# A change to a kernel

A Trainium2 kernel in raw Bass. Each change is traced through the code before it is run; then its result is given, and at the end why.

## The inputs

From the reference program:

~~~python
D_MODEL = 1024
BATCH = 1
SEQ = 1024
DEPTH = 1
MEM_LEN = 256
EXPAND = 2
D_MIX = EXPAND * D_MODEL
GLA_HEADS = 4
GLA_HEAD_K = 128
GLA_HEAD_V = 256
GLA_KEY_WIDTH = GLA_HEADS * GLA_HEAD_K
GLA_VAL_WIDTH = GLA_HEADS * GLA_HEAD_V
GLA_LOWRANK = 16
GLA_GATE_TAU = 16.0
HGRN_HEADS = 4
HGRN_HEAD_DIM = 128
HGRN_WIDTH = HGRN_HEADS * HGRN_HEAD_DIM
LB_FLOOR = 1e-30
XATTN_HEADS = 4
XATTN_HEAD_DIM = 128
XATTN_WIDTH = XATTN_HEADS * XATTN_HEAD_DIM
SPLIT_SIZES = (GLA_KEY_WIDTH, GLA_KEY_WIDTH, GLA_VAL_WIDTH, GLA_LOWRANK,
               HGRN_WIDTH, HGRN_WIDTH, HGRN_WIDTH,
               XATTN_WIDTH,
               D_MIX)
D_IN_PROJ = 6160
CHUNK = 16
NORM_EPS = 1e-6
GRID_W = 64
CTX_LEN = 256
N_MIXERS = 2
N_CONV_LAYERS = (DEPTH + N_MIXERS - 1) // N_MIXERS
N_DELTA_LAYERS = DEPTH // N_MIXERS
CONV_WIDTH = 31
DN_HEADS = 8
DN_HEAD_DIM = D_MODEL // DN_HEADS
DN_SHORT_CONV = 5
DN_CHUNK = 64
N_DIRS = 2
DN_QKV = 3 * D_MODEL
FFN_HIDDEN = 4 * D_MODEL
EPS = 1e-6
def setup_inputs(seed=0):
    out = dict(first_inputs(seed))
    for name, value in second_inputs(seed + 1).items():
        if name != "x":
            out[name + "_2"] = value
    return out
def setup_inputs(seed=0):
    import zlib
    import numpy as np
    out = dict(_drawn_inputs(seed))
    spreads = {}
    factors = {'gla_b_gate': 3.319,
     'norm1_g_2': 8.0,
     'norm2_g_2': 17.492,
     'final_g_2': 19.491,
     'conv_b_pw1_2': 8.0,
     'conv_b_dw_2': 8.0,
     'conv_ln_g_2': 23.051,
     'conv_ln_b_2': 23.63,
     'conv_b_pw2_2': 40.894}
    for name, (base, spread) in spreads.items():
        noise = np.random.default_rng([zlib.crc32(name.encode()), seed]).standard_normal(out[name].shape)
        drawn = base * np.exp(spread * noise) if base else spread * noise
        out[name] = __import__('jax').numpy.asarray(drawn.astype(out[name].dtype))
    for name, factor in factors.items():
        out[name] = (out[name] * factor).astype(out[name].dtype)
    return out
~~~

## The kernel

This version passes the check below. Parts that the changes do not touch are left out, as marked.

~~~python
from contextlib import ExitStack
import numpy as np
import concourse.bass as bass
from concourse import mybir
F32 = mybir.dt.float32
F32R = mybir.dt.float32r
U8 = mybir.dt.uint8
ALU = mybir.AluOpType
ACT = mybir.ActivationFunctionType
AXX = mybir.AxisListType.X
T = 1024
D = 1024
NT = T // 128
KT = D // 128
EPS = 1e-6
SCALE = 128.0 ** -0.5
FLOOR = 1e-30
SEG = 64
NSEG = T // SEG
TAPS = 31
PAD = TAPS // 2
SEGP = SEG + 2 * PAD
NG = 4
GT = 4
HG = 8
NW = 4
# ... lines 27 to 33 stand in the diff
        ("w_dw", 8 * TAPS), ("b_dw", 8), ("ln_g", 8), ("ln_b", 8), ("b_pw2", 8)]
VOFF, _o = {}, 0
for _n, _c in VECS:
    VOFF[_n] = _o
# ... lines 38 to 78 left out
class Queue:
    def __init__(self, sem):
        self.sem, self.ops = sem, []
    def __call__(self, fn, *waits):
        ws = list(flat(waits))
# ... lines 84 to 89 left out
    def dma(self, chan, fn, *waits):
        ws = list(flat(waits))
# ... lines 92 to 96 left out
        self.ops.append((op, chan.sem))
        return Dma(chan.sem, chan.count)
    def number(self):
        n = 0
        for op, sem in self.ops:
            if sem is None and op.needed:
                n += 1
            op.count = n
    def emit(self, eng):
        seen = {}
        for op, dsem in self.ops:
# ... lines 108 to 113 left out
            if dsem is not None:
# ... lines 115 to 122 left out
        self.items, self.n, self.free = items, 0, [None] * len(items)
    def take(self):
        i = self.n % len(self.items)
        self.n += 1
        return i, self.items[i], self.free[i]
def build_program(nc, wall, wmod, xT, memT, vecs, gup, ident_d, masks_d, out, oscr):
    es = ExitStack()
    with es:
# ... lines 131 to 133 left out
        def at(name, cols, dt, off):
            assert off + cols * size[dt] <= END, (name, off + cols * size[dt] - END)
            return nc.alloc_sbuf_tensor_at(name, [128, cols], dt, offset=off)
        def take(name, cols, dt=F32):
            o = base[0]
            base[0] += (cols * size[dt] + 31) // 32 * 32
            return at(name, cols, dt, o)
        hb0 = base[0]
# ... lines 142 to 146 left out
        ident = take("ident", 128)
        ones = take("ones", 128)
        masks = take("masks", 7 * 256, U8)
        vec = take("vec", NV)
        small = take("small", 176)
# ... lines 152 to 155 left out
        K4 = 4096
        BANKS = [es.enter_context(nc.psum_tensor(f"B{i}", [128, 512], F32))[:, :] for i in range(8)]
        def sem(name):
            return es.enter_context(nc.semaphore(name))
        PE, AC, DV, PO, SP = (Queue(sem(f"s_{n}")) for n in ("pe", "act", "dve", "pool", "sp"))
        G, S, O = Ring(BANKS[0:3]), Ring(BANKS[3:6]), Ring(BANKS[6:8])
        def chan(name):
            return Chan(sem(name))
        def vcol(name, i=0):
            o = VOFF[name] + i
            return vec[:, o:o + 1]
# ... lines 167 to 169 left out
        def copy(o, i, *w, scale=None):
            if scale is None:
                return AC(lambda e: e.activation(o, i, ACT.Copy), *w)
            return AC(lambda e: e.activation(o, i, ACT.Copy, scale=scale), *w)
        def act(o, i, f, *w, **kw):
            return AC(lambda e: e.activation(o, i, f, **kw), *w)
        def tt(o, a, b, op, *w, q=None):
            return (q or DV)(lambda e: e.tensor_tensor(o, a, b, op), *w)
        def ts(o, a, s1, s2, op0, op1, *w, q=None):
            if s2 is None:
                return (q or DV)(lambda e: e.tensor_scalar(o, a, s1, None, op0), *w)
            return (q or DV)(lambda e: e.tensor_scalar(o, a, s1, s2, op0, op1), *w)
        def stt(o, a, s, b, op0, op1, *w):
            return DV(lambda e: e.scalar_tensor_tensor(out=o, in0=a, scalar=s, in1=b, op0=op0, op1=op1), *w)
        def mm(o, l, r, st, sp, *w, skip=False):
            return PE(lambda e: e.matmul(o, l, r, start=st, stop=sp, skip_group_check=skip), *w)
# ... lines 186 to 190 left out
        mhalf = small[:, 0:8]
        t_mh = PO(lambda e: e.memset(mhalf, -0.5))
        raw_ch = [chan(f"d_raw{i}") for i in range(NW)]
        n_units = len(UNITS)
        load_tok, split_tok, done_tok = {}, {}, {}
        hi_by = [AC]
        at_unit = [0]
        def u_split():
            q = len(split_tok)
            while len(load_tok) <= q:
                u_load()
            s = slice(q % NW * 1024, q % NW * 1024 + 1024)
            raw, hi, lo = RAW[:, s], WH[:, s], WL[:, s]
            if hi_by[0] is AC:
                th = copy(hi, raw, load_tok[q], done_tok.get(q - NW))
            else:
                th = ts(hi, raw, 1.0, 0.0, ALU.mult, ALU.add, load_tok[q], done_tok.get(q - NW), q=PO)
            tl = tt(lo, raw, hi.bitcast(F32), ALU.subtract, load_tok[q], th, q=PO)
            split_tok[q] = (hi, lo, th, tl)
            now["pool"] += 2.3
# ... lines 211 to 228 left out
        bg, bg2 = [], []
        credit = [0.0]
        rate = [0.5]
        turn = [0]
        def tick(us):
            credit[0] += rate[0] * us
            while credit[0] >= 1.0 and (bg or bg2):
                credit[0] -= 1.0
                step()
            if not (bg or bg2):
                credit[0] = min(credit[0], 1.0)
            now["pe"] += us
            for lane in lanes:
                while lanes[lane] and now[lane] < now["pe"] + AHEAD:
# ... lines 243 to 256 stand in the diff
        def step():
            turn[0] += 1
            lane = bg2 if (bg2 and turn[0] % 2) or not bg else bg
            step_in(lane)
        def step_in(lane):
            try:
                next(lane[0])
            except StopIteration:
                lane.pop(0)
        def drain(upto=0):
            while len(bg) > upto:
                step()
            while bg2 and not upto:
                step_in(bg2)
        PASS = 0.2133
        def gemm(outs, w, wt, rhs, rt, nk):
            hi, lo, th, tl = w
# ... lines 274 to 283 left out
        hbt = {}
        def hb(part, k, h=None):
            o = part * 8 * T + k * T
            return HB[:, o:o + T] if h is None else HB[:, o + h * 512:o + h * 512 + 512]
        def hb_tok(part, k, h):
# ... lines 289 to 298 left out
        def project(kind, evac, before=None):
# ... lines 300 to 314 left out
        def cut(x, h):
            return x[:, h * 512:(h + 1) * 512]
# ... lines 317 to 326 left out
        def by_halves(units, rhs, rt, nk, evac, between=None, outer=False):
            got = [u_get(*kind) for kind, _ in units]
            for h in range(2):
                if outer:
                    bs = [B.take() for _ in got]
                    toks = gemm_units([w for j, *w in got], [(h, bank, free) for i, bank, free in bs], unit_k, rhs, rt, nk)
                    for (j, *w), (kind, tiles), (i, bank, free), tok in zip(got, units, bs, toks):
                        B.free[i] = evac(tiles[0][0], h, bank, tok)
                        if h:
                            u_done(j, tok)
                else:
                    for (j, *w), (kind, tiles) in zip(got, units):
                        for f, wt in tiles:
                            i, bank, free = B.take()
                            tok = gemm([(h, bank, free)], w, wt, rhs, rt, nk)[h]
                            B.free[i] = evac(f, h, bank, tok)
                        if h:
                            u_done(j, tok)
                if h == 0 and between:
                    between()
            return tok
        def sums(acc, tacc, tiles=range(NT), into=None, first=True, last=True):
            i, bank, free = into or S.take()
            for t in tiles:
                tok = mm(bank[:, t:t + 1], acc[:, t * 128:(t + 1) * 128], ones[:, 0:1],
                         first and (into is None or t == tiles[0]), last, tacc, t_ones, free, skip=True)
            return i, bank[:, tiles[0]:tiles[-1] + 1], tok
# ... lines 354 to 357 left out
        def spread(r, tr_, dg, take, *w):
            n = r.shape[1]
            td = tt(dg.rearrange("p (c n) -> p c n", c=n), ident[:, :].unsqueeze(1).to_broadcast([128, n, 128]),
                    r.unsqueeze(2).to_broadcast([128, n, 128]), ALU.mult, tr_, t_ident, *w)
            i, ps, free = take()
            for h in range(n // 4):
                tok = mm(ps[:, h * 512:h * 512 + 512], ones[:, :], dg[:, h * 512:h * 512 + 512], True, True,
                         td, t_ones, free)
            return i, ps, tok
# ... lines 367 to 394 left out
        sqf, ta = [None] * 4, [None, None]
# ... lines 396 to 488 left out
        S = Ring(BANKS[3:5])
        rate[0] = 0.8
        j0, *w0 = u_get("glr")
        j1, *w1 = u_get("gq", 0)
        got = [G.take(), G.take(), G.take(), O.take()]
# ... lines 494 to 514 left out
        G.free[2], O.free[0], O.free[1] = tq0[0], tq0[1], tk0[0]
        S_free = S.free
        S = Ring(BANKS[3:6])
        S.free = S_free + [tk0[1]]
# ... lines 519 to 710 left out
        def values(name, i, vslot):
            ja, *wa = u_get(name, i, 0)
            jb, *wb = u_get(name, i, 1)
            vb = VB[vslot]
            for hf in range(4):
                gi, ps, free = G.take()
                for tl_ in range(2):
                    t = 2 * hf + tl_
                    for k in range(8):
                        hi, lo, th, tl = wa if k < 4 else wb
                        for n, (a, b, tb) in enumerate(((0, hi, th), (1, hi, th), (0, lo, tl))):
                            tok = mm(ps[:, tl_ * 256:(tl_ + 1) * 256], hb(a, k)[:, t * 128:(t + 1) * 128],
                                     b[:, (k % 4) * 256:(k % 4 + 1) * 256], k == 0 and n == 0, k == 7 and n == 2,
                                     tb, hbt[k, 0][a], free)
                        tick(3 * PASS / 2)
                if hf == 3:
                    u_done(ja, tok)
                    u_done(jb, tok)
                for tl_ in range(2):
                    t = 2 * hf + tl_
                    tv = copy(vb[:, t * 256:(t + 1) * 256], ps[:, tl_ * 256:(tl_ + 1) * 256], tok, v_free[vslot], t_R,
                              scale=xr_r[:, t:t + 1])
                G.free[gi] = tv
            return tv
# ... lines 735 to 772 left out
        rate[0] = RATE[0]
        nset = 0
        for h in range(4):
# ... lines 776 to 790 left out
            else:
                project(("gq", h), keep(tqs, q_out), lambda: drain(1))
# ... lines 793 to 816 left out
        ex, pr, om, fl = (lbw[:, 4 * i:4 * i + 4] for i in range(4))
        t1 = tt(ex, lb_, lb_, ALU.subtract, t_vec)
        t1 = act(ex, ex, ACT.Exp, t1)
        t2 = DV(lambda e: e.reciprocal(pr, ex), t1)
        t2 = tt(pr, pr, ex, ALU.mult, t2)
        t2 = tt(ex, pr, pr, ALU.subtract, t2)
        t_fl = ts(fl, ex, FLOOR, None, ALU.max, None, t2)
        t_om = ts(om, ex, -1.0, 1.0, ALU.mult, ALU.add, t2)
        rate[0] = RATE[1]
        for pr_ in range(2):
            got = []
            for i in range(2):
# ... lines 829 to 838 left out
                project(("hq", h), h_out(q, tqs), lambda: drain(1 if i == 0 else 0))
# ... lines 840 to 855 left out
        rate[0] = RATE[2]
        for h in range(4):
# ... lines 858 to 863 left out
            project(("xq", h), xq_out, lambda: drain(1))
# ... lines 865 to 869 left out
        xo = x0 + K4
# ... lines 871 to 875 left out
        MACC = [at(f"MACC{i}", 512, F32, xo + 14 * K4 + i * 2048) for i in range(2)]
        MRAW = at("MODRAW", 1536, F32, xo + 14 * K4 + 4096)
        ga_free, oi_free = [p2_done] * 2, [p2_done] * 2
        mx_free = [p2_done] * 2 + [None] * 3
        oi_ch = [chan("d_oi0"), chan("d_oi1")]
        mx_tok = {}
        def after_cross():
            drain()
# ... lines 884 to 913 left out
        modcol = modv[:, 0:48]
        t_mod = {}
# ... lines 916 to 920 left out
        def mod_load(n):
            if n < 96:
                dst = MRAW[:, n % 3 * 512:n % 3 * 512 + 512]
                mod_tok[n] = SP.dma(mod_ch[n % 3], lambda e: e.dma_start(dst, wmod[n, :, :]), mod_free[n % 3])
        def mod_sum(last=1):
# ... lines 926 to 935 left out
            cs = slice(c * 4, c * 4 + 4)
            S.free[si] = t_mod[c] = tt(modcol[:, cs], bank[:, 0:4], vcols("b_mod", 48)[:, cs], ALU.add, tp)
            mod_st["acc"][c % 2] = tp
        def mods(count):
            mod_sum()
            for n in range(mod_st["n"], min(96, mod_st["n"] + count)):
                c, k = n // 8, n % 8
                src = MRAW[:, n % 3 * 512:n % 3 * 512 + 512]
                acc, old = MACC[c % 2], mod_st["acc"][c % 2]
                if k == 0:
                    t = ts(acc[:, :], src, sc[:, 0:1], None, ALU.mult, None, mod_tok[n], t_sc, old)
                else:
                    t = stt(acc[:, :], src, sc[:, k:k + 1], acc[:, :], ALU.mult, ALU.add, mod_tok[n], old)
                mod_st["acc"][c % 2] = mod_free[n % 3] = t
                mod_load(n + 3)
                if k == 7:
                    mod_st["done"] = (c, t, 0)
            mod_st["n"] = min(96, mod_st["n"] + count)
        x_tok = [None] * 8
        res = [RES[:, f * T:(f + 1) * T] for f in range(8)]
        def rh(f, h):
            return RES[:, f * T + h * 512:f * T + h * 512 + 512]
# ... lines 958 to 964 stand in the diff
            if t_acc[h] is None:
                t_acc[h] = act(acc[:, cs], rh(f, h), ACT.Square, *w, **kw)
                return
            i = sqn["n"] % len(sqn["buf"])
# ... lines 969 to 975 stand in the diff
        ACC2 = at("ACC2", 1024, F32, xo + 3 * K4)
        SQP = [at(f"SQP{i}", 512, F32, xo + i * 2048) for i in range(4)]
        sta, stb = [None, None], [None, None]
        def wo_rhs(g):
            return lambda part, k, h: MX[(4 * g + k) % NM_][part][:, h * 512:(h + 1) * 512]
        def wo_tok(g):
            return lambda part, k, h: mx_tok[4 * g + k, h][part]
# ... lines 983 to 988 stand in the diff
                return t
            return evac
        rate[0] = RATE[3]
        t_sc = act(sc, vcols("c", 8), ACT.Silu, t_vec)
# ... lines 993 to 998 left out
        mod_st["acc"] = [tail[0], tail[0]]
# ... lines 1000 to 1006 left out
        B = Ring(BANKS[0:6])
        B.free = G.free + S.free
        S = O
        R1, R2, RR, W1 = small[:, 80:88], small[:, 88:96], small[:, 96:104], small[:, 104:112]
        DG = at("DG", 1024, F32, xo + 14 * K4)
        TM = [at(f"TM{i}", 512, F32, xo + 6 * K4 + i * 2048) for i in range(4)]
        A1 = small[:, 112:120]
        tm_free, tm_n = [None] * 4, [0]
# ... lines 1015 to 1033 stand in the diff
            t1 = tt(hs(RR, h), hs(R1, h), hs(R1, h), ALU.mult, tr1)
            t2 = tt(hs(R2, h), hs(RR, h), ss2, ALU.mult, t1, tp2)
            S.free[si] = t2
            _, tr2 = inv_root(hs(R2, h), hs(R2, h), D, t2)
            t_rr = tt(hs(RR, h), hs(R1, h), hs(R2, h), ALU.mult, tr2, t2)
# ... lines 1039 to 1048 stand in the diff
        for g in range(NG):
            if g == NG - 1:
                sqn["buf"], sqn["free"] = SQP, [None] * 4
            if g < NG - 1:
# ... lines 1053 to 1055 left out
            else:
                mods(96)
                mod_sum(0)
                ta = ts(A1, modcol[:, 8:16], 1.0, None, ALU.add, None, t_mod[2], t_mod[3])
                ta = tt(A1, A1, vcols("n1", 8), ALU.mult, ta)
                t_w1 = tt(W1, A1, vcols("fin_w", 8), ALU.mult, ta)
# ... lines 1062 to 1065 left out
            for k in range(4):
                mx_free[(4 * g + k) % NM_] = tok
            for e in range(4 * g + 5, min(4 * g + 9, 16)):
                hb_free[0] = mixed(e, B)
                mods(4)
        drain()
        p4 = [None]
        xo = x0
        CO = [at(f"CO{f}", 1024, F32, xo + f * K4) for f in range(8)]
        UPW = NSEG * SEGP
        UP = [at(f"UP{i}", UPW, F32, xo + 8 * K4 + i * UPW * 4) for i in range(4)]
        po = xo + 8 * K4 + 4 * UPW * 4
# ... lines 1078 to 1124 stand in the diff
            tu = []
            for h in range(2):
# ... lines 1127 to 1155 stand in the diff
                lanes_step()
                ufree = up_ring.free[ui]
            up_ring.free[ui] = None
            return ui, up, ufree
        rate[0] = 1.0
        got = [u_get("pa", 0), u_get("pg", 0), u_get("pa", 1)]
        banks = {}
        bg.append(between_blocks(1))
        for h in range(2):
            if h == 1:
                drain()
# ... lines 1167 to 1172 left out
        p4[0] = [rt_[7, 0], rt_[7, 1], hbt[7, 0], hbt[7, 1], tm_free, sqn["free"], sta, stb, t_r1]
        conv_state.update(sg=p4, dve=p4, pool=[p4, p4])
        for i in range(4):
            pads = [seg(UP[i])[:, :, 0:PAD], seg(UP[i])[:, :, PAD + SEG:SEGP]]
            up_ring.free[i] = [DV(lambda e, p=p: e.memset(p, 0.0), p4) for p in pads]
        hi_by[0] = AC
        def product(*kind):
            j, *w = u_get(*kind)
            out_ = []
            for h in range(2):
                i, bank, free = B.take()
# ... lines 1184 to 1189 stand in the diff
            g_b = [banks[1, h] for h in range(2)] if f == 0 else product("pg", f)
            tus = []
            for h in range(2):
                (ai, ab, atok), (gi, gb, gtok) = a_b[h], g_b[h]
                t1 = B.free[gi] = act(cut(SG, h), gb, ACT.Sigmoid, gtok, conv_state["sg"], bias=vcol("b_pw1", 8 + f))
                tu = B.free[ai] = stt(seg(up)[:, 8 * h:8 * h + 8, PAD:PAD + SEG], ab.rearrange("p (s t) -> p s t", s=8),
                                      vcol("b_pw1", f), seg(SG)[:, 8 * h:8 * h + 8, :], ALU.add, ALU.mult,
# ... lines 1197 to 1300 stand in the diff
            i = ev_n[0] % 4
            ev_n[0] += 1
            ev = EV[i]
            t1 = act(ev[:, :], bank, ACT.Identity, tok, ev_free[i], tgb, scale=modcol[:, 16 + f:17 + f],
# ... lines 1305 to 1336 stand in the diff
            hb_half[0] = PE.ops[-1][0]
            hb_free[0] = hb_half[0]
            bg.append(before_mlp(0))
        hb_half = [None]
        tok = by_halves([(("pw2", f), plain(f)) for f in (5, 6, 7)], hb, hb_tok, 8, pw2_evac, first_half_done)
        drain()
        hb_free[0] = tok
        NH = 2 * GT
        HID = [(at(f"HIDH{i}", 1024, F32R, xo + (2 * i) * K4), at(f"HIDL{i}", 1024, F32R, xo + (2 * i + 1) * K4))
               for i in range(NH)]
        RL = at("RL", 512, F32, xo + 2 * NH * K4)
# ... lines 1348 to 1351 left out
        def hid_evac(i, h, bank, tok):
            s = i % NH
            hi, lo = HID[s]
            cs = slice(h * 512, (h + 1) * 512)
            t1 = act(RL[:, :], bank, ACT.Relu, tok, rl_free[0], p6)
            t2 = stt(bank, bank, 0.0, RL[:, :], ALU.max, ALU.mult, t1)
            th = copy(hi[:, cs], bank, t2, hid_free[s], p6)
            tl = tt(lo[:, cs], bank, hi[:, cs].bitcast(F32), ALU.subtract, th, t2, hid_free[s], p6)
# ... lines 1360 to 1362 left out
        FIN = [at(f"FIN{i}", 1024, F32, hb0 + i * K4) for i in range(8)]
        SQ4 = [at(f"SQ4{i}", 512, F32, hb0 + i * 2048) for i in range(4)]
        ACC4, DG4 = FIN[2], FIN[3]
        st4 = [None, None]
        t_w1 = None
        def w2_rhs(g):
            return lambda part, k, h: HID[(GT * g + k) % NH][part][:, h * 512:(h + 1) * 512]
        def w2_tok(g):
            return lambda part, k, h: hid_tok[GT * g + k, h][part]
        def w2_evac(g):
# ... lines 1373 to 1378 stand in the diff
            return evac
        R4 = small[:, 160:168]
# ... lines 1381 to 1388 stand in the diff
                yield
            si, Rb, tR = spread(hs(R4, h), tr_, DG4[:, h * 512:(h + 1) * 512], S.take, hb_free[0])
            for k in range(8):
                t1 = stt(rh(k, h), rh(k, h), vcol("fin_g", k), Rb, ALU.mult, ALU.mult, tR, rt_[k, h], st4[h])
                outs.append(SP.dma(o_ch[8 * h + k], lambda e, k=k: e.dma_start(
                    out[k * 128:(k + 1) * 128, h * 512:(h + 1) * 512], rh(k, h)), t1))
        bg.append(before_mlp(1))
        got = [u_get("w1", i) for i in range(3)]
        held = []
        for h in range(2):
            if h == 1:
                drain()
# ... lines 1401 to 1411 left out
        for i in range(3, GT):
            t_w1 = one_unit(("w1", i), plain(i), hb, hb_tok, 8, hid_evac)
        for g in range(HG):
            if g + 1 < HG:
                for i in range(GT):
                    n = (g + 1) * GT + i
                    t_w1 = one_unit(("w1", n), plain(n), hb, hb_tok, 8, hid_evac)
                for j2 in range(4):
                    tok = one_unit(("w2", g, j2), pair(j2), w2_rhs(g), w2_tok(g), GT, w2_evac(g))
            else:
# ... lines 1422 to 1426 left out
                drain()
                bg.append(last_norm(1))
                drain()
# ... lines 1430 to 1454 left out
    kv, pw1, pw2 = f["w_mem_kv"][0], f["conv_w_pw1_2"][0], f["conv_w_pw2_2"][0]
    w1, w2 = f["mlp_w1_2"][0], f["mlp_w2_2"][0]
    OFF = {}
    at = 0
# ... lines 1459 to 1496 left out
    parts = {"norm_w": f["norm_w"], "b_gate": f["gla_b_gate"], "gla_nw": f["gla_norm_w"], "lb": f["hgrn_lower_bounds"],
             "hgrn_nw": f["hgrn_norm_w"], "mem_nw": f["mem_norm_w"], "x_nw": f["xattn_norm_w"],
             "fin_w": f["final_norm_w"], "c": f["c_2"], "b_mod": f["b_mod_2"], "n1": f["norm1_g_2"],
             "n2": f["norm2_g_2"], "fin_g": f["final_g_2"], "b_pw1": f["conv_b_pw1_2"], "b_dw": f["conv_b_dw_2"],
             "ln_g": f["conv_ln_g_2"], "ln_b": f["conv_ln_b_2"], "b_pw2": f["conv_b_pw2_2"]}
# ... lines 1502 to 1504 left out
    ident = np.eye(128, dtype=np.float32)
# ... lines 1506 to 1525 left out
~~~

## The check

Each version is built for the chip and then run in the instruction-level simulator with its race detector on. The run must end, and the outputs must be finite and agree with the reference within bounds. A version can fail by a data race, a semaphore race, a deadlock, NaN or inf, wrong values, a read of memory that it has not written, or a refusal by the build. The simulator fills memory that was never written with NaN and refuses most reads of bytes that still belong to an earlier tile.

## Change 1, to the kernel above

~~~diff
--- before.py
+++ after.py
@@ -27,7 +27,7 @@
 RATE = [0.9, 1.1, 2.0, 1.5, 0.85]
 WAIT = [3, 9, 3]
 CONV = ["dve", "pool", "dve", "dve", "pool", "dve", "dve", "pe"]
-LN_AT = 14
+BY_HALVES, FROM_MEAN, MEAN_OF, STAT_AT = (4, 6), (6,), (0, 1, 2), (10, 14, 18, 22)
 AHEAD = 2.5
 VECS = [("norm_w", 8), ("b_gate", 4), ("gla_nw", 2), ("lb", 4), ("hgrn_nw", 1), ("mem_nw", 8), ("x_nw", 1),
         ("fin_w", 8), ("c", 8), ("b_mod", 48), ("n1", 8), ("n2", 8), ("fin_g", 8), ("b_pw1", 16),
@@ -243,14 +243,15 @@
                     lane_step(lane)
         lanes = {"dve": [], "pool": []}
         now = {"pe": 0.0, "dve": 0.0, "pool": 0.0}
-        COST = {"dve": 1.2, "pool": 2.35}
         def lane_add(lane, work):
             if not lanes[lane]:
                 now[lane] = max(now[lane], now["pe"])
             lanes[lane].append(work)
         def lane_step(lane):
-            now[lane] += COST[lane]
-            step_in(lanes[lane])
+            try:
+                now[lane] += next(lanes[lane][0])
+            except StopIteration:
+                lanes[lane].pop(0)
         def lanes_step():
             lane = min((x for x in lanes if lanes[x]), key=lambda x: now[x])
             lane_step(lane)
@@ -958,7 +959,11 @@
         rt_ = {}
         def load_res(f):
             rt_[f, 0] = rt_[f, 1] = SP.dma(x_ch[f], lambda e, f=f: e.dma_start(res[f], xT[:, f, :]), p2_done, tail[0])
-        sqn = {"free": [None] * 4, "n": 0, "buf": None}
+        sqn = {"free": [None] * 4, "n": 0, "buf": None, "late": []}
+        def add_late():
+            for f in sqn["late"]:
+                f()
+            sqn["late"] = []
         def add_sq(acc, f, h, t_acc, *w, scale=None):
             kw = {} if scale is None else {"scale": scale}
             cs = slice(h * 512, (h + 1) * 512)
@@ -969,7 +974,9 @@
             sqn["n"] += 1
             b = sqn["buf"][i]
             q = act(b[:, :], rh(f, h), ACT.Square, *w, sqn["free"][i], **kw)
-            sqn["free"][i] = t_acc[h] = tt(acc[:, cs], acc[:, cs], b[:, :], ALU.add, q, t_acc[h])
+            def add():
+                sqn["free"][i] = t_acc[h] = tt(acc[:, cs], acc[:, cs], b[:, :], ALU.add, q, t_acc[h])
+            sqn["late"].append(add)
         def pair(j2):
             return [(2 * j2 + ff, lambda a, k, ff=ff: a[:, k * 256 + ff * 128:k * 256 + ff * 128 + 128]) for ff in range(2)]
         ACC1 = at("ACC1", 1024, F32, xo + 2 * K4)
@@ -983,6 +990,7 @@
         def wo_evac(g):
             def evac(f, h, bank, tok):
                 t = rt_[f, h] = tt(rh(f, h), rh(f, h), bank, ALU.add, tok, rt_[f, h])
+                add_late()
                 if g == NG - 1:
                     add_sq(ACC1, f, h, sta, t, ga_free, oi_free)
                     add_sq(ACC2, f, h, stb, t, ga_free, oi_free, scale=vcol("fin_w", f))
@@ -1015,19 +1023,27 @@
         hb_free = [None]
         def hs(x, h):
             return x[:, 4 * h:4 * h + 4]
-        def modulated(k, h, TM, scol, shift, Rb, tR, *w):
-            i = tm_n[0] % len(TM)
-            tm_n[0] += 1
-            tm = TM[i]
-            t1 = stt(tm[:, :], rh(k, h), scol, Rb, ALU.mult, ALU.mult, tR, tm_free[i], rt_[k, h], *w)
-            th = act(hb(0, k, h), tm[:, :], ACT.Identity, t1, hb_free[0], bias=shift)
-            tl = stt(hb(1, k, h), tm[:, :], shift, hb(0, k, h).bitcast(F32), ALU.add, ALU.subtract, t1, th, hb_free[0])
-            tm_free[i] = tl
-            hbt[k, h] = (th, tl)
-            return t1
+        def modulated(h, TM, scol, shift, Rb, tR, *w):
+            low = None
+            for k in range(8):
+                i = tm_n[0] % len(TM)
+                tm_n[0] += 1
+                tm, sh = TM[i], shift[:, k:k + 1]
+                t1 = stt(tm[:, :], rh(k, h), scol[:, k:k + 1], Rb, ALU.mult, ALU.mult, tR, tm_free[i], rt_[k, h], *w)
+                if low:
+                    low()
+                th = act(hb(0, k, h), tm[:, :], ACT.Identity, t1, hb_free[0], bias=sh)
+                def low(k=k, tm=tm, sh=sh, i=i, t1=t1, th=th):
+                    tl = stt(hb(1, k, h), tm[:, :], sh, hb(0, k, h).bitcast(F32), ALU.add, ALU.subtract, t1, th, hb_free[0])
+                    tm_free[i] = tl
+                    hbt[k, h] = (th, tl)
+                if k == 7:
+                    low()
+                yield t1
         def between_blocks(h):
-            for _ in range(WAIT[0]):
+            for _ in range(WAIT[0] + h):
                 yield
+            add_late()
             si, ss, tp = sums(ACC1, sta[h], range(4 * h, 4 * h + 4))
             S.free[si], tr1 = inv_root(hs(R1, h), ss, D, tp)
             si, ss2, tp2 = sums(ACC2, stb[h], range(4 * h, 4 * h + 4))
@@ -1039,10 +1055,8 @@
             for _ in range(WAIT[1]):
                 yield
             si, Rb, tR = spread(hs(RR, h), t_rr, DG[:, h * 512:(h + 1) * 512], S.take, mod_st["acc"])
-            for k in range(8):
-                if k:
-                    yield
-                t1 = modulated(k, h, TM, W1[:, k:k + 1], modcol[:, k:k + 1], Rb, tR, t_w1, t_mod[0], t_mod[1], mx_free[1])
+            for t1 in modulated(h, TM, W1, modcol[:, 0:8], Rb, tR, t_w1, t_mod[0], t_mod[1], mx_free[1]):
+                yield
             S.free[si] = t1
             t_r1[h] = tr1
         t_r1 = [None] * 2
@@ -1078,47 +1092,67 @@
         SG = CO[7]
         PR = [at(f"PR{i}", 1024, F32, po + i * K4) for i in range(3)]
         UPH, UPL = at("UPH", UPW, F32R, hb0), at("UPL", UPW, F32R, hb0 + UPW * 4)
-        DGH = [at(f"DGH{i}", 128, F32R, hb0 + 12 * 1024 + i * 1024) for i in range(4)]
-        DGL = [at(f"DGL{i}", 128, F32R, hb0 + 12 * 1024 + i * 1024 + 512) for i in range(4)]
-        WTH, WTL = at("WTH", 32, F32R, hb0 + 4 * K4), at("WTL", 32, F32R, hb0 + 4 * K4 + 128)
-        M6B, DG6 = at("M6B", 1024, F32, hb0 + 5 * K4), at("DG6", 1024, F32, hb0 + 6 * K4)
-        YT = [at(f"YT{i}", 1024, F32, hb0 + (8 + i) * K4) for i in range(3)]
+        DGH = [at(f"DGH{i}", 128, F32R, hb0 + (12 + i) * 1024) for i in range(TAPS)]
+        DGL = [at(f"DGL{i}", 128, F32R, hb0 + (12 + i) * 1024 + 512) for i in range(TAPS)]
+        WTH, WTL = at("WTH", 32, F32R, hb0 + 43 * 1024), at("WTL", 32, F32R, hb0 + 43 * 1024 + 128)
+        DG6 = [at(f"DG6{h}", 512, F32, hb0 + (44 + 4 * h) * 1024) for h in range(2)]
+        DGR1 = [at(f"DGR1{h}", 512, F32, hb0 + (52 + 4 * h) * 1024) for h in range(2)]
+        YT = [at(f"YT{i}", 512, F32, hb0 + (46 + 4 * i) * 1024) for i in range(4)]
+        M3B = [at(f"M3B{h}", 512, F32, hb0 + (60 + 2 * h) * 1024) for h in range(2)]
+        R1B = at("R1B", 1024, F32, xo + 17 * K4 + 2048)
         def seg(b):
             return b[:, :].rearrange("p (s t) -> p s t", s=NSEG)
         up_ring = Ring(UP)
-        co_tok = [None] * 8
+        co_tok = {}
         conv_state = {}
         def tap(up, k):
             return seg(up)[:, :, k:k + SEG]
         def wcol(f, k):
             return vcol("w_dw", f * TAPS + k)
+        def parts(f):
+            return [(0, 8), (8, 16)] if f in BY_HALVES else [(0, 16)]
+        def finished(f, a, b, t):
+            for h in range(a // 8, b // 8):
+                co_tok[f, h] = t
         def conv_dve(f, ui, up, tu):
-            co, other = seg(CO[f]), seg(PR[2])
-            ta = DV(lambda e: e.tensor_scalar(co, tap(up, 0), wcol(f, 0), vcol("b_dw", f), ALU.mult, ALU.add), tu, p4)
-            tb = DV(lambda e: e.tensor_scalar(other, tap(up, 1), wcol(f, 1), None, ALU.mult), tu, conv_state["dve"])
-            for k in range(2, TAPS):
-                yield
-                dst = co if k % 2 == 0 else other
-                t = stt(dst, tap(up, k), wcol(f, k), dst, ALU.mult, ALU.add, ta if k % 2 == 0 else tb)
-                if k % 2 == 0:
-                    ta = t
+            for a, b in parts(f):
+                co, other = seg(CO[f])[:, a:b, :], seg(PR[2])[:, a:b, :]
+                def src(k):
+                    return tap(up, k)[:, a:b, :]
+                cost = 1.2 if b - a == 16 else 0.67
+                ta = ts(co, src(0), wcol(f, 0), vcol("b_dw", f), ALU.mult, ALU.add, tu, p4)
+                if f in FROM_MEAN:
+                    m = M3B[a // 8][:, :].rearrange("p (s t) -> p s t", s=8)
+                    tb = stt(other, src(1), wcol(f, 1), m, ALU.mult, ALU.subtract, tu, conv_state["dve"], ln["mb"])
                 else:
-                    tb = t
+                    tb = ts(other, src(1), wcol(f, 1), None, ALU.mult, None, tu, conv_state["dve"])
+                for k in range(2, TAPS):
+                    yield cost
+                    dst = co if k % 2 == 0 else other
+                    t = stt(dst, src(k), wcol(f, k), dst, ALU.mult, ALU.add, ta if k % 2 == 0 else tb)
+                    if k % 2 == 0:
+                        ta = t
+                    else:
+                        tb = t
+                conv_state["dve"] = t2 = tt(co, co, other, ALU.add, ta, tb)
+                finished(f, a, b, t2)
+                yield cost
             up_ring.free[ui] = t
-            co_tok[f] = tt(co, co, other, ALU.add, ta, tb)
-            conv_state["dve"] = co_tok[f]
         def conv_pool(f, ui, up, tu):
-            co = seg(CO[f])
-            t = act(co, tap(up, 0), ACT.Identity, tu, p4, scale=wcol(f, 0), bias=vcol("b_dw", f))
-            for k in range(1, TAPS):
-                i = k % 2
-                tp_ = act(seg(PR[i]), tap(up, k), ACT.Copy, tu, conv_state["pool"][i], scale=wcol(f, k))
-                t = tt(co, co, seg(PR[i]), ALU.add, tp_, t, q=PO)
-                conv_state["pool"][i] = t
-                yield
+            n = 0
+            for a, b in parts(f):
+                co = seg(CO[f])[:, a:b, :]
+                t = act(co, tap(up, 0)[:, a:b, :], ACT.Identity, tu, p4, scale=wcol(f, 0), bias=vcol("b_dw", f))
+                for k in range(1, TAPS):
+                    i, n = n % 2, n + 1
+                    pr = seg(PR[i])[:, a:b, :]
+                    tp_ = act(pr, tap(up, k)[:, a:b, :], ACT.Copy, tu, conv_state["pool"][i], scale=wcol(f, k))
+                    t = tt(co, co, pr, ALU.add, tp_, t, q=PO)
+                    conv_state["pool"][i] = t
+                    yield 2.35 * (b - a) / 16
+                finished(f, a, b, t)
             up_ring.free[ui] = tp_
-            co_tok[f] = t
-        def conv_pe(f, up, tus, free_hb, at_tap):
+        def pe_operands(f, up, tus, free_hb):
             w = vcols("w_dw", 8 * TAPS)[:, f * TAPS:(f + 1) * TAPS]
             tw = copy(WTH[:, 0:TAPS], w, t_vec, free_hb)
             twl = tt(WTL[:, 0:TAPS], w, WTH[:, 0:TAPS].bitcast(F32), ALU.subtract, tw)
@@ -1127,29 +1161,22 @@
                 sl = slice(h * UPW // 2, (h + 1) * UPW // 2)
                 th = copy(UPH[:, sl], up[:, sl], tus, free_hb)
                 tu.append((th, tt(UPL[:, sl], up[:, sl], UPH[:, sl].bitcast(F32), ALU.subtract, th)))
-            got = [B.take() for _ in range(2)]
-            dfree = [None] * 4
+            return tw, twl, tu
+        diag = {}
+        def conv_pe(f, h, tw, twl, tu, at_tap):
+            i, bank, free = B.take()
             for k in range(TAPS):
-                dh, dl = DGH[k % 4], DGL[k % 4]
-                tdh = act(dh[:, :], ident[:, :], ACT.Copy, tw, dfree[k % 4], scale=WTH[:, k:k + 1].bitcast(F32))
-                tdl = act(dl[:, :], ident[:, :], ACT.Copy, twl, dfree[k % 4], scale=WTL[:, k:k + 1].bitcast(F32))
-                for n, (d, u, td) in enumerate(((dh, UPH, tdh), (dh, UPL, tdh), (dl, UPH, tdl))):
-                    for h in range(2):
-                        tok = mm(got[h][1], d[:, :], tap(u, k)[:, h * 8:(h + 1) * 8, :], k == 0 and n == 0,
-                                 k == TAPS - 1 and n == 2, td, tu[h], got[h][2])
-                dfree[k % 4] = tok
-                tick(6 * PASS)
+                if k not in diag:
+                    diag[k] = (act(DGH[k][:, :], ident[:, :], ACT.Copy, tw, scale=WTH[:, k:k + 1].bitcast(F32)),
+                               act(DGL[k][:, :], ident[:, :], ACT.Copy, twl, scale=WTL[:, k:k + 1].bitcast(F32)))
+                tdh, tdl = diag[k]
+                for n, (d, u, td) in enumerate(((DGH[k], UPH, tdh), (DGH[k], UPL, tdh), (DGL[k], UPH, tdl))):
+                    tok = mm(bank, d[:, :], tap(u, k)[:, h * 8:(h + 1) * 8, :], k == 0 and n == 0,
+                             k == TAPS - 1 and n == 2, td, tu[h], free)
+                tick(3 * PASS)
                 if k in at_tap:
                     at_tap[k]()
-            return got, tok
-        DGR1 = at("DGR1", 1024, F32, hb0 + 7 * K4)
-        R1B = at("R1B", 1024, F32, xo + 17 * K4 + 2048)
-        t_r1b = []
-        def first_norm_rows():
-            for h in range(2):
-                i, Rb, tR = spread(hs(R1, h), t_r1[h], cut(DGR1, h), S.take, last_pw1)
-                t_r1b.append(copy(cut(R1B, h), Rb, tR, p4))
-                S.free[i] = t_r1b[-1]
+            return i, bank, tok
         def take_up():
             ui, up, ufree = up_ring.take()
             while ufree is None:
@@ -1184,6 +1211,95 @@
                 out_.append((i, bank, gemm([(h, bank, free)], w, unit_k, hb, hb_tok, 8)[h]))
             u_done(j, out_[1][2])
             return out_
+        M3, DL, RV, D2, DR = (small[:, 120 + 8 * i:128 + 8 * i] for i in range(5))
+        ln = {"n": 0, "bank": None, "open": [True, True], "v": [None, None]}
+        y_free = [None] * 4
+        y_tok = {}
+        def first_mean():
+            while not all((f, h) in co_tok for f in MEAN_OF for h in range(2)):
+                lanes_step()
+            into = B.take()
+            for f in MEAN_OF:
+                i, ss, tp = sums(CO[f], [co_tok[f, 0], co_tok[f, 1]], range(8), into, f == MEAN_OF[0], f == MEAN_OF[-1])
+            ln["mu"] = B.free[into[0]] = ts(M3, into[1][:, 0:8], 1.0 / (len(MEAN_OF) * 128), None, ALU.mult, None, tp)
+        def mean_rows(free_hb):
+            ln["mb"] = []
+            for h in range(2):
+                i, Rb, tR = spread(hs(M3, h), ln["mu"], DG6[h][:, :], B.take, free_hb)
+                B.free[i] = copy(M3B[h][:, :], Rb, tR, free_hb)
+                ln["mb"].append(B.free[i])
+        def first_norm_rows():
+            for h in range(2):
+                i, Rb, tR = spread(hs(R1, h), t_r1[h], DGR1[h][:, :], S.take, last_pw1)
+                S.free[i] = copy(cut(R1B, h), Rb, tR, p4)
+                t_r1b.append(S.free[i])
+        t_r1b = []
+        def shift(f, h):
+            c = cut(CO[f], h)
+            y_tok[f, h] = tt(c, c, M3B[h][:, :], ALU.subtract, ln["mb"], co_tok[f, h])
+        def shifts(tiles):
+            for f in tiles:
+                for h in range(2):
+                    shift(f, h)
+                    yield 0.6
+        def stats(f, h, last=False):
+            i = ln["n"] % 4
+            ln["n"] += 1
+            y, src, bank = YT[i], cut(CO[f], h), ln["bank"][h][1]
+            q = act(y[:, :], src, ACT.Square, y_tok[f, h], y_free[i], last_pw1)
+            for c, a, t in ((4, src, y_tok[f, h]), (0, y, q)):
+                if c and f in MEAN_OF:
+                    continue
+                for n in range(4):
+                    tp = mm(bank[:, c + n:c + n + 1], a[:, n * 128:(n + 1) * 128], ones[:, 0:1], ln["open"][h], last,
+                            t, ln["bank"][h][2], skip=True)
+                    ln["open"][h] = False
+            y_free[i] = ln["v"][h] = tp
+        def both_stats(f):
+            while not all((f, h) in y_tok for h in range(2)):
+                lanes_step()
+            for h in range(2):
+                stats(f, h)
+        def last_stats(h, pe_bank):
+            while not all((f, h) in co_tok for f in range(7)):
+                lanes_step()
+            for f in (4, 5):
+                shift(f, h)
+            y_tok[6, h] = co_tok[6, h]
+            i, bank, t_pe = pe_bank
+            y_tok[7, h] = B.free[i] = stt(cut(CO[7], h), bank, vcol("b_dw", 7), M3B[h][:, :], ALU.add, ALU.subtract,
+                                          t_pe, ln["mb"], conv_state["sg"])
+            for f in (4, 5, 6, 7):
+                stats(f, h, f == 7)
+        lo_ = xo + 8 * K4
+        DGV, DGD = [DG6[0], at("DGV", 512, F32, lo_)], [DGR1[0], at("DGD", 512, F32, lo_ + 2048)]
+        z_tok = {}
+        def normed(h):
+            bank = ln["bank"][h][1]
+            t1 = ts(hs(DL, h), bank[:, 4:8], 1.0 / D, None, ALU.mult, None, ln["v"][h])
+            t2 = S.free[ln["bank"][h][0]] = ts(hs(RV, h), bank[:, 0:4], 1.0 / D, EPS, ALU.mult, ALU.add, ln["v"][h])
+            t1 = tt(hs(D2, h), hs(DL, h), hs(DL, h), ALU.mult, t1)
+            t2 = tt(hs(RV, h), hs(RV, h), hs(D2, h), ALU.subtract, t1, t2)
+            t_rv = PO(lambda e: e.tensor_tensor(hs(RV, h), hs(RV, h), mhalf[:, 0:4], ALU.pow), t2, t_mh)
+            t_dr = tt(hs(DR, h), hs(DL, h), hs(RV, h), ALU.mult, t_rv)
+            for _ in range(WAIT[2]):
+                yield
+            free = [list(co_tok.values()), t_pe] if h else [ln["mb"], t_r1b]
+            ri, Rb, tR = spread(hs(RV, h), t_rv, DGV[h][:, :], B.take, free)
+            di, Db, tD = spread(hs(DR, h), t_dr, DGD[h][:, :], B.take, free)
+            for f in range(8):
+                c = cut(CO[f], h)
+                t1 = tt(c, c, Rb, ALU.mult, tR, y_tok[f, h], ln["v"][h])
+                t2 = tt(c, c, Db, ALU.subtract, tD, t1)
+                z_tok[f, h] = act(c, c, ACT.Silu, t2, scale=vcol("ln_g", f), bias=vcol("ln_b", f))
+                if h:
+                    split_z(f, h)
+                yield
+            B.free[ri], B.free[di] = t1, t2
+        def split_z(f, h):
+            th = copy(hb(0, f, h), cut(CO[f], h), z_tok[f, h], hb_free[0])
+            tl = tt(hb(1, f, h), cut(CO[f], h), hb(0, f, h).bitcast(F32), ALU.subtract, th, hb_free[0], q=PO)
+            hbt[f, h] = (th, tl)
         for f in range(8):
             ui, up, ufree = take_up()
             a_b = [banks[2 * f, h] for h in range(2)] if f < 2 else product("pa", f)
@@ -1197,104 +1313,46 @@
                                       atok, t1, ufree)
                 tus.append(tu)
             conv_state["sg"] = tus
+            now["dve"] += 1.4
             if CONV[f] != "pe":
-                now["dve"] += 1.4
                 lane_add(CONV[f], {"dve": conv_dve, "pool": conv_pool}[CONV[f]](f, ui, up, tus))
         last_pw1 = g_b[1][2]
         hi_by[0] = PO
-        M6, DL, RV, D2, DR = (small[:, 120 + 8 * i:128 + 8 * i] for i in range(5))
-        ln = {"y": [last_pw1] * 3, "n": 0}
-        vsum, dsum = [], []
-        def first_mean():
-            vsum.extend(S.take())
-            dsum.extend(S.take())
-            while not all(co_tok[:6]):
-                lanes_step()
-            into = B.take()
-            for f in range(6):
-                i, ss, tp = sums(CO[f], co_tok[f], range(8), into, f == 0, f == 5)
-            ln["mu"] = B.free[into[0]] = ts(M6, into[1][:, 0:8], 1.0 / (6 * 128), None, ALU.mult, None, tp)
-        def shift_rows():
-            ln["m6b"] = []
-            for h in range(2):
-                i, Rb, tR = spread(hs(M6, h), ln["mu"], cut(DG6, h), B.take, last_pw1)
-                B.free[i] = copy(cut(M6B, h), Rb, tR, last_pw1)
-                ln["m6b"].append(B.free[i])
-        def squares(f, t_y, h=None):
-            i = ln["n"] % 3
-            ln["n"] += 1
-            ws = range(2) if h is None else (h,)
-            src, y = (CO[f][:, :], YT[i][:, :]) if h is None else (cut(CO[f], h), cut(YT[i], h))
-            q = act(y, src, ACT.Square, t_y, ln["y"][i])
-            for t in [4 * hh + n for hh in ws for n in range(4)]:
-                ln["v"] = tp = mm(vsum[1][:, t:t + 1], YT[i][:, t * 128:(t + 1) * 128], ones[:, 0:1],
-                                  f == 0 and t == 0, f == 7, q, vsum[2], skip=True)
-            ln["y"][i] = tp
-        def shifted(f):
-            co_tok[f] = tt(CO[f][:, :], CO[f][:, :], M6B[:, :], ALU.subtract, ln["m6b"], ln["mu"], co_tok[f], q=PO)
-        sched = {LN_AT - 8: first_norm_rows, LN_AT: first_mean, LN_AT + 2: lambda: (shift_rows(), shifted(0), shifted(1))}
-        for f in range(2, 6):
-            sched[LN_AT + 3 + 2 * (f - 2)] = lambda f=f: (shifted(f), squares(f - 2, co_tok[f - 2]))
-        pe_banks, t_pe = conv_pe(7, up, tus, last_pw1, sched)
+        pe_ops = pe_operands(7, up, tus, last_pw1)
+        first_mean()
+        ln["bank"] = None
+        def means_out():
+            mean_rows(last_pw1)
+            lanes["dve"].insert(1, shifts(range(4)))
+        def take_sums():
+            first_norm_rows()
+            ln["bank"] = [S.take(), S.take()]
+        sched = {1: means_out, 4: take_sums}
+        for f in range(4):
+            sched[STAT_AT[f]] = lambda f=f: both_stats(f)
+        rate[0] = 1.0
+        b0 = conv_pe(7, 0, *pe_ops, sched)
+        last_stats(0, b0)
+        bg.append(normed(0))
+        b1 = conv_pe(7, 1, *pe_ops, {})
+        t_pe = b1[2]
         while lanes["dve"] or lanes["pool"]:
             lanes_step()
-        squares(4, co_tok[4])
-        squares(5, co_tok[5])
-        c6 = co_tok[6]
-        done = [[], []]
-        for f in (6, 7):
-            for h in range(2):
-                ch_ = cut(CO[f], h)
-                if f == 6:
-                    t = tt(ch_, ch_, cut(M6B, h), ALU.subtract, ln["m6b"], c6)
-                else:
-                    i, bank, _ = pe_banks[h]
-                    t = B.free[i] = stt(ch_, bank, vcol("b_dw", 7), cut(M6B, h), ALU.add, ALU.subtract, t_pe,
-                                        ln["m6b"], conv_state["sg"])
-                done[h].append(t)
-        for f in (6, 7):
-            for h in range(2):
-                t = done[h][f - 6]
-                for c in range(4 * h, 4 * h + 4):
-                    td_ = mm(dsum[1][:, c:c + 1], CO[f][:, c * 128:(c + 1) * 128], ones[:, 0:1],
-                             f == 6 and c == 0, f == 7, t, dsum[2], skip=True)
-                squares(f, t, h)
-        co_tok[6], co_tok[7] = [done[h][0] for h in range(2)], [done[h][1] for h in range(2)]
-        c_all = list(co_tok)
-        lo_ = xo + 8 * K4
-        DGV = at("DGV", 1024, F32, lo_)
-        DGD = at("DGD", 1024, F32, lo_ + K4)
-        ZT = [at(f"ZT{i}", 512, F32, lo_ + 2 * K4 + i * 2048) for i in range(6)]
-        t1 = S.free[dsum[0]] = ts(DL, dsum[1][:, 0:8], 1.0 / D, None, ALU.mult, None, td_)
-        t2 = S.free[vsum[0]] = ts(RV, vsum[1][:, 0:8], 1.0 / D, EPS, ALU.mult, ALU.add, ln["v"])
-        t1 = tt(D2, DL, DL, ALU.mult, t1)
-        t2 = tt(RV, RV, D2, ALU.subtract, t1, t2)
-        t_rv = PO(lambda e: e.tensor_tensor(RV, RV, mhalf, ALU.pow), t2, t_mh)
-        t_dr = tt(DR, DL, RV, ALU.mult, t_rv)
-        hb_free[0] = [last_pw1, t_pe, ln["v"], c_all]
-        zf, n_z = [c_all] * 6, 0
-        sp = [[spread(hs(RV, h), t_rv, cut(DGV, h), B.take, c_all), spread(hs(DR, h), t_dr, cut(DGD, h), B.take, c_all)]
-              for h in range(2)]
-        for h in range(2):
-            (ri, Rb, tR), (di, Db, tD) = sp[h]
-            for f in range(8):
-                ch_, i = cut(CO[f], h), n_z % 6
-                z = ZT[i]
-                n_z += 1
-                t1 = tt(ch_, ch_, Rb, ALU.mult, tR, co_tok[f])
-                t2 = tt(ch_, ch_, Db, ALU.subtract, tD, t1)
-                t3 = act(z[:, :], ch_, ACT.Silu, t2, zf[i], scale=vcol("ln_g", f), bias=vcol("ln_b", f))
-                th = copy(hb(0, f, h), z[:, :], t3, hb_free[0])
-                tl = tt(hb(1, f, h), z[:, :], hb(0, f, h).bitcast(F32), ALU.subtract, th, hb_free[0], q=PO)
-                zf[i] = tl
-                hbt[f, h] = (th, tl)
-            B.free[ri], B.free[di] = t1, t2
-        p5 = [hbt[7, 0], hbt[7, 1], t2, t3]
-        GBV = small[:, 136:144]
+        drain()
+        last_stats(1, b1)
+        while len(split_tok) < len(load_tok):
+            u_split()
+        hb_free[0] = [last_pw1, t_pe, ln["v"]]
+        for f in range(8):
+            split_z(f, 0)
+        bg.append(normed(1))
+        conv_done = [list(co_tok.values()), list(y_tok.values()), t_pe, conv_state["pool"]]
+        p5 = [conv_done]
+        GBV = small[:, 120:128]
         tgb = tt(GBV, modcol[:, 16:24], vcols("b_pw2", 8), ALU.mult, t_mod[4], t_mod[5])
-        ACC3 = at("ACC3", 1024, F32, xo)
-        sqn["buf"], sqn["free"], sqn["n"] = [at(f"SQ3{i}", 512, F32, xo + K4 + i * 2048) for i in range(4)], [p5] * 4, 0
-        EV = [at(f"EV{i}", 512, F32, xo + 3 * K4 + i * 2048) for i in range(4)]
+        ACC3 = at("ACC3", 1024, F32, xo + 10 * K4)
+        sqn["buf"], sqn["free"], sqn["n"] = [at(f"SQ3{i}", 512, F32, xo + 11 * K4 + i * 2048) for i in range(4)], [p5] * 4, 0
+        EV = [at(f"EV{i}", 512, F32, xo + 13 * K4 + i * 2048) for i in range(4)]
         ev_free, ev_n = [p5] * 4, [0]
         st3 = [None, None]
         def pw2_evac(f, h, bank, tok):
@@ -1305,32 +1363,35 @@
                      bias=GBV[:, f:f + 1])
             t2 = stt(rh(f, h), rh(f, h), vcol("fin_w", f), cut(R1B, h), ALU.mult, ALU.mult, t_r1b, rt_[f, h])
             ev_free[i] = rt_[f, h] = tt(rh(f, h), rh(f, h), ev[:, :], ALU.add, t1, t2)
+            add_late()
             add_sq(ACC3, f, h, st3, rt_[f, h], p5)
             return t1
         R3, A2 = small[:, 160:168], small[:, 168:176]
         ta = ts(A2, modcol[:, 32:40], 1.0, None, ALU.add, None, t_mod[8], t_mod[9])
         t_a2 = tt(A2, A2, vcols("n2", 8), ALU.mult, ta)
-        DG3 = at("DG3", 1024, F32, xo + 5 * K4)
-        TN = [at(f"TN{i}", 512, F32, xo + 6 * K4 + i * 2048) for i in range(4)]
+        DG3 = at("DG3", 1024, F32, xo + 15 * K4)
+        TN = [at(f"TN{i}", 512, F32, xo + i * 2048) for i in range(4)]
         def before_mlp(h):
-            for _ in range(WAIT[0]):
+            for _ in range(WAIT[0] + h):
                 yield
+            add_late()
             si, ss, tp = sums(ACC3, st3[h], range(4 * h, 4 * h + 4))
             S.free[si], tr_ = inv_root(hs(R3, h), ss, D, tp)
             for _ in range(WAIT[2]):
                 yield
             si, Rb, tR = spread(hs(R3, h), tr_, DG3[:, h * 512:(h + 1) * 512], S.take, p5)
-            for k in range(8):
-                if k:
-                    yield
-                t1 = modulated(k, h, TN, A2[:, k:k + 1], modcol[:, 24 + k:25 + k], Rb, tR, t_a2, t_mod[6], t_mod[7], p5)
+            for t1 in modulated(h, TN, A2, modcol[:, 24:32], Rb, tR, t_a2, t_mod[6], t_mod[7], p5):
+                yield
             S.free[si] = t1
             mlp_in[h] = t1
         mlp_in = [None, None]
         def plain(f):
             return [(f, unit_k)]
         rate[0] = 1.0
-        tok = by_halves([(("pw2", f), plain(f)) for f in range(3)], hb, hb_tok, 8, pw2_evac, outer=True)
+        def normed_all():
+            drain()
+            p5[0] = [conv_done, list(hbt.values()), list(z_tok.values())]
+        tok = by_halves([(("pw2", f), plain(f)) for f in range(3)], hb, hb_tok, 8, pw2_evac, normed_all, True)
         for f in (3, 4):
             one_unit(("pw2", f), plain(f), hb, hb_tok, 8, pw2_evac)
         def first_half_done():
@@ -1373,6 +1434,7 @@
             def evac(f, h, bank, tok):
                 t = rt_[f, h] = stt(rh(f, h), bank, modcol[:, 40 + f:41 + f], rh(f, h), ALU.mult, ALU.add, tok,
                                     t_mod[10], t_mod[11], rt_[f, h], mlp_in)
+                add_late()
                 if g == HG - 1:
                     add_sq(ACC4, f, h, st4, t, hb_free[0])
                 return t
@@ -1381,8 +1443,9 @@
         o_ch = [chan(f"d_out{i}") for i in range(16)]
         outs = []
         def last_norm(h):
-            for _ in range(WAIT[0]):
+            for _ in range(WAIT[0] + h):
                 yield
+            add_late()
             si, ss, tp = sums(ACC4, st4[h], range(4 * h, 4 * h + 4))
             S.free[si], tr_ = inv_root(hs(R4, h), ss, D, tp)
             for _ in range(WAIT[2]):
~~~

### Trace

1. The hunks in order.
- `LN_AT` gives way to `BY_HALVES`, `FROM_MEAN`, `MEAN_OF`, `STAT_AT`. Lane generators now yield their cost.
- `add_sq` defers its add into `sqn["late"]`, and evacs and norm generators flush it.
- `modulated` becomes a generator with the low part one step late.
- The HB overlay is re-laid: 31 `DGH`/`DGL`, `DG6`, `DGR1`, `YT`, `M3B`.
- Convolutions of tiles 4 and 6 run by halves, and `conv_pe` runs one half per call.
- LayerNorm becomes `first_mean`, `shift`, `stats`, `normed(h)`, `split_z`.
- `GBV`, `ACC3`, `SQ3`, `EV`, `DG3`, `TN` move, and `normed_all` is passed as `between`.

2. HB overlay, offsets from `hb0`. UPW is 16*94 = 1504, so UPH is 0..6016 and UPL 6016..12032, under 12288. DGH[30] starts at 42K and DGL[30] ends at 43K; WTH/WTL follow at 43K. DG6 is at 44-46K and 48-50K, YT at 46, 50, 54, 58K (2K each), DGR1 at 52-54K and 56-58K, M3B at 60-64K. Nothing overlaps, and the end is the 64K of HB.

3. Does a diagonal write outrun the pw1 readers of HB? The new `act(DGH[k]...)` waits only on `tw`, and `tw` is `copy(WTH..., t_vec, free_hb)` with `free_hb = last_pw1`, the last pw1 matmul. The Trainium skill's TensorE page says matmuls complete in program order, so every pw1 read precedes. The old `dfree` wait guarded a four-slot rotation; each tap now owns a slot and `diag` is filled once, so nothing is overwritten.

4. Can convolution 6 read `ln["mb"]` before `means_out` sets it? The dve lane holds 0, 2, 3, 5, 6. Each full convolution yields 30 times 1.2 = 36, so 6 starts after at least 144 on the lane clock, plus 1.4 per tile. The products cost PE about 10.2 + 6*20.5 = 133, and `tick` lets a lane reach `now["pe"] + 2.5`. `take_up` for f=5, 6, 7 waits on tiles 1, 2, 3, and none of those forces tile 5. Two taps add 1.3. Tile 6 is therefore unstarted at tap 1. `insert(1, shifts(range(4)))` lands behind tile 5, and tiles 0..3 have finished by then (tile 1 by the `first_mean` loop, the others by lane order).

5. Statistics in PSUM. `take_sums` takes both S banks after `first_norm_rows` released them. For h=0 the first matmul is f=0, column 0, `start` from `ln["open"]`; the bank's bits clear, and columns 1..3 then overwrite. Columns 4..7 are first written by f=3, with bits still clear, so they overwrite too. f=4, 5, 6 accumulate, and f=7 sets stop. The bits follow the PSUM page, and h=1 has its own bank.
   Are the sums complete? Tiles 0, 1, 2 lack column 4, but M3 is exactly their mean, so their centred sum is zero. Tile 6 starts its odd chain with `ALU.mult, ALU.subtract` by M3B, so it comes out already shifted. Tile 7 subtracts in its evacuation. DL and RV - DL² are right.

6. `normed(0)` overlapping the second half. It waits `ln["v"][0]`, the last stats matmul of that half; PE had waited on all squares and shifts. It overwrites only `cut(CO[f],0)`, while tiles 4 and 6 still write rows 8..16, the other 2 KiB. DGV[0]=DG6[0] waits `ln["mb"]` and DGD[0]=DGR1[0] waits `t_r1b`, both evacuations of the previous users. Its B takes are two of six, and b0 was released by `y_tok[7,0] = B.free[i]`.

7. `split_z(f,0)` writes hb(1,3,0)=44-46K (DG6[0]), hb(1,5,0) (DGR1[0]) and hb(1,7,0) (M3B[0]). `hb_free[0]` is `[last_pw1, t_pe, ln["v"]]`, set after `last_stats(1, b1)`. The last `tp` follows, on PE, the spreads drained before it and waits for y_tok[7,1], the last DVE use of M3B. The hb h=1 halves hold YT and the rest of the overlay, and they close by the same tokens.

8. Second `normed`. DGV[1] and DGD[1] sit at xo+32768..36864, inside UP[0]; the wait is all of `co_tok` and `t_pe`. ACC3 spans 40960..45056, SQ3 to 53248, EV to 61440, DG3 to 65536, over UP1..3 and PR0..2. `p5` holds `conv_done`, which has `co_tok`, `t_pe` and the pool products' readers. TN lies on CO[0..1], still read by `split_z`; `normed_all` drains, then puts `hbt` and `z_tok` into `p5[0]` before any `before_mlp` runs. `GBV` takes small[120:128], M3's columns, last read in `mean_rows`; DVE has since waited on `ln["mb"]`, so that read finished. RV at 136 stays free for `normed(1)`.

9. B ring from `first_mean` on: slot 0 mean, 1 b0, 2 and 3 mean rows, 4 b1, 5 and 0 normed(0), then pw2 takes 1, 2, 3, normed(1) 4 and 5, and the second half 0, 1, 2. Each `free` is set before its reuse: slot 4 in `last_stats(1)`, slots 5 and 0 by the drain.

10. Deferred adds. Each evac calls `add_late()` before its own `add_sq`, so at most two adds wait with four buffers, and the buffer's `free` is set before it comes round. The last pair is flushed in the generators ahead of `sums`. With `modulated`, `low` for k runs at k+1, and k=7 flushes itself; TM[i] is reused four steps later. The trailing yield only delays what follows the loop (`S.free[si]`, and `t_r1[h]` or `mlp_in[h]`), at the latest until `drain`.

11. Convolution by halves. In `conv_pool` n runs 30 per half, so PR parity continues with `conv_state["pool"][i]`. `up_ring.free` is set after the last half. In `conv_dve` the second half waits `conv_state["dve"]`.

12. `while len(split_tok) < len(load_tok): u_split()`. Could a split find `done_tok.get(q - NW)` still None and overwrite a WH slot not yet used? All pw1 units are done by then. The loads reach an extent set in left-out `u_load`/`u_get`, so the printed lines do not show a load more than four past the done units. This stays a doubt, not a finding.

13. Operand rules. The Pool `tensor_tensor` calls touch SBUF only. Each new DVE instruction has at most one PSUM input: bank with M3B, or CO with Rb. Matmul outputs stay in one bank.

14. Weighing: no fault is shown. The riskiest new access is `split_z` and `normed` reusing HB and UP bytes, closed by `hb_free[0] = [last_pw1, t_pe, ln["v"]]` and `conv_done`. The eager split loop is the remaining doubt; if it failed, it would be as a race or wrong values. The forecast is a pass.

Verdict before the run: it passes the check (chance of passing: 76 in 100).

### Result

The version passed the check.

## Why change 1 passed

A near version read memory that it had not written, or went out of bounds:

~~~text
RuntimeError: Attempt to read data for sbuf tensor CO6_134 (id: 91) accessed memory that's potentially conflicting with
  - MXL0_105 (line 136, 
~~~

From that version to this one:

~~~diff
--- before.py
+++ after.py
@@ -1121,10 +1121,10 @@
                     return tap(up, k)[:, a:b, :]
                 cost = 1.2 if b - a == 16 else 0.67
-                ta = DV(lambda e: e.tensor_scalar(co, src(0), wcol(f, 0), vcol("b_dw", f), ALU.mult, ALU.add), tu, p4)
+                ta = ts(co, src(0), wcol(f, 0), vcol("b_dw", f), ALU.mult, ALU.add, tu, p4)
                 if f in FROM_MEAN:
                     m = M3B[a // 8][:, :].rearrange("p (s t) -> p s t", s=8)
                     tb = stt(other, src(1), wcol(f, 1), m, ALU.mult, ALU.subtract, tu, conv_state["dve"], ln["mb"])
                 else:
-                    tb = DV(lambda e: e.tensor_scalar(other, src(1), wcol(f, 1), None, ALU.mult), tu, conv_state["dve"])
+                    tb = ts(other, src(1), wcol(f, 1), None, ALU.mult, None, tu, conv_state["dve"])
                 for k in range(2, TAPS):
                     yield cost
@@ -1349,5 +1349,5 @@
         conv_done = [list(co_tok.values()), list(y_tok.values()), t_pe, conv_state["pool"]]
         p5 = [conv_done]
-        GBV = small[:, 136:144]
+        GBV = small[:, 120:128]
         tgb = tt(GBV, modcol[:, 16:24], vcols("b_pw2", 8), ALU.mult, t_mod[4], t_mod[5])
         ACC3 = at("ACC3", 1024, F32, xo + 10 * K4)
~~~

The easiest break is in `conv_dve`. `DV(...)` stores a lambda in `self.ops`, and `emit` walks that list later. The new loop `for a, b in parts(f):` rebinds `co`, `other`, `a` and `b`, so a stored lambda that names them sees the last half.

Only tile 6 is both in `BY_HALVES` and on the dve lane. In the near version its first-tap lambda would, for both halves, write segments 8 to 16. The first half would then start with the k = 2 `stt`, whose `dst` was bound when built: it reads CO6 bytes that no instruction had written. The message fits: a read of `CO6_134` meets bytes of `MXL0_105`. The reading instruction is not printed, but of the lines that differ only the `ta` line touches CO6.

`ta = ts(co, src(0), ...)` closes it, because arguments are evaluated at the call. The rule comes from the code and Python's closures. The earlier `conv_dve` bound `co` once per generator, so its lambda was safe. The `tb` edit changes nothing for tile 6, which takes the `FROM_MEAN` branch.

The other differing line, `GBV = small[:, 120:128]`, keeps GBV off RV (columns 136 to 143), whose 140 to 143 `normed(1)` writes. No run shows that fault (not run).

On a chip. No chip run of this version is shown, and a pass in the simulator leaves that open.

The trace in hindsight. The forecast was right, but no step tested when the stored lambdas read `co` and `src`, the risk the near version shows. Step 11 looked at the halves and closed them on `conv_state["dve"]`, which orders tokens and does not fix what a lambda captures. Step 8 did reach the second repaired line: "RV at 136 stays free for `normed(1)`". Steps 2, 3, 6, 7 and 8 dealt with the reuse of HB and UP bytes, and their offsets recount correctly. The last sentence of step 7 is wrong on one point: not all the rest of the overlay lies in h=1 halves. UPH, UPL, DGH and DGL span both halves, and DG6[1] at 48K and DGR1[1] at 56K lie in hb(1,4,0) and hb(1,6,0), h=0 halves that `split_z(f, 0)` writes; the same tokens close them, so its conclusion stands. Step 12 rested on left-out `u_load` and `u_get`; the pass settles that doubt for the simulator. Step 4 relied on tick costs inside a left-out `gemm`.

To carry over. When a body whose instructions are queued as lambdas is wrapped in a loop over halves, check that each lambda gets its slices as call arguments or as default arguments (as in `lambda e, f=f:`) rather than from names the loop rebinds.
